# A change to a kernel

A Trainium2 kernel in raw Bass. Each change is traced through the code before it is run; then its result is given, and at the end why.

## The inputs

From the reference program:

~~~python
D_MODEL = 1024
BATCH = 1
SEQ = 512
DEPTH = 1
D_POOL = D_MODEL
POOL_GROUPS = 4
POOL_GROUP_DIM = D_POOL // POOL_GROUPS
POOL_WINDOWS = (2, 4, 8, 16)
D_MLSTM = D_MODEL
MLSTM_HEADS = 4
HEAD_DIM = D_MLSTM // MLSTM_HEADS
N_DIRS = 2
CONV_WIDTH = 5
CHUNK = 128
N_BRANCHES = 2
EPS = 1e-6
NEG_INIT = -1e30
SPLIT_SIZES = (D_POOL, D_POOL, D_MLSTM, D_MLSTM, D_MLSTM, D_MLSTM, D_MLSTM,
               2 * N_DIRS * MLSTM_HEADS, D_MODEL, D_MODEL)
D_IN = 2 * D_POOL + 5 * D_MLSTM + 2 * N_DIRS * MLSTM_HEADS + N_BRANCHES * D_MODEL
DEPTH_2 = 2
HEAD_DIM_2 = 64
A_Q_HEADS = 6
A_KV_HEADS = 2
WINDOW = 128
B_HEADS = 6
MOBA_BLOCK = 256
MOBA_TOPK = 3
MOBA_Q_CHUNK = 64
C_HEADS = 12
FOX_Q_BLOCK = 128
MEM_HEADS = 4
MEM_LEN = 256
EVEN_MIX = (A_Q_HEADS + B_HEADS + MEM_HEADS) * HEAD_DIM_2
ODD_MIX = (C_HEADS + MEM_HEADS) * HEAD_DIM_2
EVEN_IN = sum(EVEN_SPLIT)
ODD_IN = sum(ODD_SPLIT)
N_ALIBI = A_Q_HEADS + B_HEADS
NEG = -1e30
SCALE = HEAD_DIM_2 ** -0.5
def setup_inputs(seed=0):
    out = dict(first_inputs(seed))
    for name, value in second_inputs(seed + 1).items():
        if name != "x":
            out[name + "_2"] = value
    return out
def setup_inputs(seed=0):
    import zlib
    import numpy as np
    out = dict(_drawn_inputs(seed))
    spreads = {}
    factors = {'conv_qk_b': 8.0,
     'b_igate': 8.0,
     'e_norm_2': 8.0,
     'e_qk_norm_2': 8.0,
     'e_sinks_2': 5.937,
     'e_mem_norm_2': 8.0,
     'o_norm_2': 8.0,
     'o_qk_norm_2': 8.0,
     'o_mem_norm_2': 8.0}
    for name, (base, spread) in spreads.items():
        noise = np.random.default_rng([zlib.crc32(name.encode()), seed]).standard_normal(out[name].shape)
        drawn = base * np.exp(spread * noise) if base else spread * noise
        out[name] = __import__('jax').numpy.asarray(drawn.astype(out[name].dtype))
    for name, factor in factors.items():
        out[name] = (out[name] * factor).astype(out[name].dtype)
    return out
~~~

## The kernel

This version passes the check below. Parts that the changes do not touch are left out, as marked.

~~~python
from collections import namedtuple
from contextlib import ExitStack
import numpy as np
import concourse.bass as bass
from concourse import mybir
F32 = mybir.dt.float32
F32R = mybir.dt.float32r
BF16 = mybir.dt.bfloat16
ACT = mybir.ActivationFunctionType
ALU = mybir.AluOpType
AX = mybir.AxisListType
P = 128
D = 1024
KT = D // P
# ... lines 15 to 22 left out
FLOOR = -3e38
# ... lines 24 to 27 left out
UW = S + 2 * PAD
CW = S + TAPS - 1
VW = HD + 2
PROB_AT = {(0, 0): 0, (1, 0): 512, (0, 1): 640, (1, 1): 1024, (0, 2): 1280, (1, 2): 1536, (0, 3): 1920, (1, 3): 2048}
# ... lines 32 to 37 left out
MEM = 256
MT = MEM // P
# ... lines 40 to 45 left out
VC = {}
# ... lines 47 to 70 left out
def edge_constants():
    out = []
    for w in WINDOWS:
        for t0 in (0, S - PAD):
            for t in range(t0, t0 + PAD):
                lo, hi = max(t - w // 2, 0), min(t + w - 1 - w // 2, S - 1)
# ... lines 77 to 87 left out
        self.eng, self.sem, self.n = eng, sem, 0
# ... lines 89 to 92 left out
def hybrid_block_then_two_attention_layers(nc, A, vecs_d, consts_d, out):
    stack = ExitStack()
    with stack:
        base = (nc.sbuf_base + 63) // 64 * 64
        K = 1024
        def at(name, shape, offset, dt=F32):
            return nc.alloc_sbuf_tensor_at(name, shape, dt, offset=base + offset)
        def sem(name):
            return stack.enter_context(nc.semaphore(name))
        HT, OP, RAW, WHI, R0, R1, R2, R3, R4, CST = (
# ... lines 103 to 149 left out
        prob = at("prob", [P, PROB], OP)
        prob_lo = at("prob_lo", [P, PROB], OP, F32R)
        prob_mid = at("prob_mid_hi", [P, S], OP + 13 * K, F32R)
        prob_hi = [[at(f"prob_first_hi{h}", [P, 2 * S], first, F32R), prob_mid,
                    at(f"prob_last_hi{h}", [P, 2 * S], last, F32R)] for h, (first, last) in enumerate(places)]
        hrow = at("hrow", [P, TT, HD], OP + 16 * K)
        hfwd = at("hfwd", [P, 2, HD], OP + 10 * K)
        hsq = at("hsq", [P, HD], OP + 12 * K)
        gbT = at("gbT", [P, KT, S], R2)
        orow1 = at("orow1", [P, TT, D], R0)
        xagain = at("xagain", [P, TT, D], R1)
        gpost = at("gpost", [P, D], R2)
        junk = at("junk", [P, TT, S], R2 + 4 * K)
        memrow = at("memrow", [P, MT, D], R3)
        memn = at("memn", [P, MT, D], R3 + 8 * K)
        memT = [(at(f"memT_hi{i}", [P, KT, MEM], place, F32R), at(f"memT_lo{i}", [P, KT, MEM], place + 8 * K, F32R))
                for i, place in enumerate((OP, R1))]
        hn_sq, hn_rs, hn_hi, hn_lo = ([at(f"{n}{L}", [P, 2, S], place + 4 * i * K, dt) for L, place in enumerate((R3, OP + 16 * K))]
# ... lines 168 to 175 left out
        for name, ntile, vcols, voff in (("e", 12, 512, 24 * K), ("o", 14, 768, 28 * K)):
            LAYERS.append((at("qk_" + name, [P, ntile, S], R1), at("v_" + name, [P, TT, vcols], R1 + voff)))
        op_raw = at("op_raw", [P, KT, S], OP + 16 * K)
        half_sums = [(at(f"half_sum{n}_hi", [P, 4, UC], HT + 8 * n * K, F32R), at(f"half_sum{n}_lo", [P, 4, UC], HT + (8 * n + 4) * K, F32R))
                     for n in range(3)]
        sum_raw = at("sum_raw", [P, 4, UC], R0 + 12 * K)
        sum_less = [at("sum_less_e", [P, 4, UC], R1 + 16 * K), at("sum_less_o", [P, 4, UC], R1 + 20 * K)]
        w_keep = [at("w_keep_e", [P, SLOT], R3), at("w_keep_o", [P, SLOT], R1 + 12 * K)]
# ... lines 184 to 195 stand in the diff
        aux = stack.enter_context(nc.psum_tensor("aux", [P, 4, S], F32))
        def V(name, j=0, n=1):
            return vecs[:, VC[name] + j:VC[name] + j + n]
# ... lines 199 to 223 left out
        tr_hi = sem("tr_hi")
        tr_lo = sem("tr_lo")
# ... lines 226 to 259 left out
        zb_ready = sem("zb_ready")
        post_in = sem("post_in")
        post_ssq = sem("post_ssq")
# ... lines 263 to 268 stand in the diff
        ln_done = sem("ln_done")
        rs_ready = sem("rs_ready")
        hn_done = sem("hn_done")
# ... lines 272 to 301 left out
        y_read = sem("y_banks_read")
        s3_ready = sem("s3_by_pool")
        sum_ready = sem("half_sums_by_vector")
# ... lines 305 to 321 left out
        SEVEN = (0, 1)
        OUT = {L: plan["eo"[L] + "_out"] for L in SEVEN}
# ... lines 324 to 327 left out
        A11_B11, S3_T3, A12_B21, S2_T2, S1_T1, S4_B22, A22_T4 = range(7)
# ... lines 329 to 343 left out
        def wait_unit_done(eng, n):
            if n in OUT_UNITS:
# ... lines 346 to 348 left out
                else:
                    eng.wait_ge(acc_ready, 2 * (OUT[SEVEN[stage_]][1] + u - 4))
# ... lines 351 to 370 left out
        def wait_split(eng, n):
            if n in STAGED:
                eng.wait_ge(term_w_split, LATE * OUT_UNITS[n][0] + OUT_UNITS[n][1] - 2)
                return
            eng.wait_ge(w_split_pool if n in BY_POOL else w_split, splits(n))
# ... lines 376 to 383 left out
        def piece(d, j):
            lo, hi = (P * j, S) if d == 0 else (0, P * (j + 1))
            return lo, hi, slice(PROB_AT[d, j], PROB_AT[d, j] + hi - lo)
        def tr_bank(k):
            return aux[:, k % 4, :]
# ... lines 389 to 422 left out
        for L, q0 in enumerate((10, 12)):
# ... lines 424 to 431 left out
        NP = len(PAIRS[0])
        NQ = NP // 2
# ... lines 434 to 447 left out
        for L in range(2):
# ... lines 449 to 483 left out
        def _(sp):
# ... lines 485 to 591 left out
            stage("e_mem", wview(A["e_w_mem_kv_2"][0]), 0)
            n = plan["e_qk"][0]
            AQ, AK, AV, BQ, BK, BV, MQ, Z = E_COLS
            tiles = [(AQ + HD2 * j, AQ + HD2 * (j + 3)) for j in range(3)] + [AK]
# ... lines 596 to 601 stand in the diff
                for c, w, col in ((0, P, AV), (P, 3 * P, BV)):
                    sp.dma_start(raw4[:, n % SLOTS, :, c:c + w],
                                 E_IN[:, 4 * u:4 * u + 4, col:col + w]).then_inc(w_loaded[n % SLOTS], 16)
# ... lines 605 to 616 left out
            def stage_sevenfold(L, view):
                n, before, at_ = OUT[L][0], L * NP, SEVEN.index(L)
# ... lines 619 to 638 left out
                sp.wait_ge(acc_ready, 2 * (plan["eo"[L] + "_z"][1] + 4))
                stored_term(T2, w_late[:, :], late_in)
                sp.wait_ge(prT_ready, before + NP)
# ... lines 642 to 647 stand in the diff
            narrow(plan["o_f"][0], O_IN, CF, C_HEADS)
            n = plan["o_qk"][0]
            for u in range(6):
# ... lines 651 to 658 left out
            def spread(h):
                if h >= 3:
                    last = max(i for i, job in enumerate(JOBS[1]) if job.bias is not None and job.bias[1] == h - 3)
# ... lines 662 to 672 left out
            at_ = SEVEN.index(1)
            def store(rows, col):
                sp.dma_start(outv[:, rows, col:col + WIDE], xrow[:, rows, col:col + WIDE]).then_inc(stored, 16)
            sp.wait_ge(y_read, 2 * at_ + 2)
            store(slice(0, 2), 0)
            sp.wait_ge(z_read, 2 * at_ + 2)
# ... lines 679 to 687 left out
        def _(pool):
# ... lines 689 to 706 left out
            def split_narrow(n, width, groups):
# ... lines 708 to 714 left out
                hi = whi[:, slot, 0:KT * P].rearrange("p (k c) -> p k c", k=KT)
                lo = wlo[:, slot, 0:KT * P].rearrange("p (k c) -> p k c", k=KT)
# ... lines 717 to 725 left out
            for b in range(len(BATCHES)):
# ... lines 727 to 731 left out
                nc.gpsimd.tensor_tensor(b21, b21, b22, ALU.subtract).then_inc(terms_made, 1)
            for u in range(4):
                split(plan["e_z"][0] + u)
            def third_sum(L):
                for k in range(4):
# ... lines 737 to 740 left out
                    nc.gpsimd.tensor_tensor(op_lo[:, k, late], op_raw[:, k, late], op_hi[:, k, late].bitcast(F32),
                                            ALU.subtract).then_inc(s3_ready, 1)
            def out_weights(L):
# ... lines 744 to 747 left out
                wait_unit_done(pool, n + A12_B21 - SLOTS)
# ... lines 749 to 759 left out
            nc.gpsimd.tensor_tensor(both[:, :, 32:32 + C_HEADS], src, both[:, :, 0:C_HEADS].bitcast(F32),
                                    ALU.subtract).then_inc(w_split_pool, 1)
# ... lines 762 to 767 left out
        def _(act):
# ... lines 769 to 772 left out
            def weight_heads(upto):
                while seen["unit"] <= min(upto, UNITS - 1):
# ... lines 775 to 780 left out
                    if n in IN_HALVES:
                        nc.scalar.activation(whi[:, slot, 0:SLOT // 2], raw[:, slot, 0:SLOT // 2], ACT.Copy).then_inc(w_hi_half, 1)
# ... lines 783 to 785 left out
                    else:
                        nc.scalar.activation(whi[:, slot, :], raw[:, slot, :], ACT.Copy).then_inc(w_hi, 1)
            def weight_head_second_half(n):
                slot = n % SLOTS
                nc.scalar.activation(whi[:, slot, SLOT // 2:SLOT], raw[:, slot, SLOT // 2:SLOT], ACT.Copy).then_inc(w_hi, 1)
            def squares(src, dst, tiles, col, wait):
                for t in range(tiles):
                    wait(t)
                    square(src, dst, t, col)
                    root(col + t)
# ... lines 796 to 799 left out
            def root(c):
                act.wait_ge(rssq_ready, seen["rssq"])
                nc.scalar.activation(small[:, c:c + 1], small[:, c:c + 1], ACT.Sqrt, scale=1.0 / D,
                                     bias=small[:, 14:15]).then_inc(rsd_ready, 1)
            def heads_of_transposes(gain, dst, cols, bank=tr_bank, tiles=range(KT)):
                for k in tiles:
                    seen["tr"] += 1
# ... lines 807 to 812 stand in the diff
                nc.scalar.activation(dst, src, ACT.Copy).then_inc(hi_ready, 1)
            def evac(a, s, half, dst, func, **kw):
                act.wait_ge(acc_ready, a * 2 + 1 + half)
# ... lines 816 to 818 left out
            def stage(name, dst, func, bias=None):
                n0, a0, units = plan[name]
                act.wait_ge(acc_free, a0)
                for u in range(units):
                    for half in range(2):
                        j = u * 2 + half
                        kw = {} if bias is None else {"bias": V(bias[0], j + bias[1])}
# ... lines 826 to 835 left out
            heads_of_transposes("pre_g", ht_hi, S, first_bank)
            weight_heads(2)
            def softplus_of_minus_abs(src, tmp):
                step(nc.scalar.activation(tmp, src, ACT.Abs))
                step(nc.scalar.activation(tmp, tmp, ACT.Exp, scale=-1.0))
# ... lines 841 to 843 left out
            for u in range(units):
                for half in range(2):
                    evac(a0 + u, (a0 + u) % 2, half, uT[:, 2 * u + half:2 * u + half + 1, PAD:PAD + S], ACT.Copy)
# ... lines 847 to 865 left out
            for d in range(2):
                nc.scalar.activation(floorc[:, :, d, :], gmT[:, :, 1, d, 0:HEADS], ACT.Exp, scale=-1.0).then_inc(floor_ready, 1)
# ... lines 868 to 876 left out
            def qk_silu(u):
                for half in range(2):
                    j = u * 2 + half
                    act.wait_ge(conv_ready, j + 1)
                    nc.scalar.activation(qkT[:, j:j + 1, :], cacc[:, j % 4:j % 4 + 1, :], ACT.Silu,
                                         bias=V("conv_b", j)).then_inc(silu_ready, 1)
# ... lines 883 to 906 left out
            def heads_of_qk(h):
                for part, tiles in enumerate(heads_tiles(h)):
                    nc.scalar.activation(qk_hi[h][part][:], qkT[:, tiles, :], ACT.Copy).then_inc(qk_hi_ready, 1)
            def heads_of_probabilities(h):
                act.wait_ge(p_ready, TT * (h + 1))
                for c, (lo, hi) in enumerate(CHUNKS):
                    nc.scalar.activation(prob_hi[h][c][:], prob[:, lo:hi], ACT.Copy).then_inc(prob_hi_ready, 1)
# ... lines 914 to 919 left out
            def decays():
                for j in range(TT):
                    for d in range(2):
# ... lines 923 to 926 left out
                        nc.scalar.activation(tile, tile, ACT.Exp, scale=-1.0).then_inc(d_ready, 1)
# ... lines 928 to 930 left out
            for h in range(HEADS):
# ... lines 932 to 942 left out
                for t in range(TT):
# ... lines 944 to 951 left out
                    nc.scalar.activation(hfwd[:, t % 2, :], aux[:, b, 0:HD], ACT.Copy,
                                         scale=small[:, 16 + 2 * (t % 2):17 + 2 * (t % 2)]).then_inc(hf_ready, 1)
# ... lines 954 to 956 left out
                nc.scalar.activation(small[:, 8:12], small[:, 4:8], ACT.Exp, scale=-0.5).then_inc(hrs_ready, 1)
# ... lines 958 to 970 left out
            memv = A["mem_2"][0].rearrange("(t p) d -> p t d", p=P)
            act.dma_start(memrow[:], memv).then_inc(mem_in, 16)
            act.dma_start(masks2[:], consts_d[:, 2 * P + 2 * S:]).then_inc(masks2_in, 16)
            stage("gb", gbT, ACT.Sigmoid, ("b_merge", KT))
            squares(memrow, memn, MT, 20, lambda t: act.wait_ge(mem_in, 16))
# ... lines 976 to 981 left out
            act.dma_start(gpost[:], A["norm_post_g"][0:1, :].to_broadcast([P, D])).then_inc(post_in, 16)
# ... lines 983 to 991 left out
                square(xrow, xnrow, t, 0)
                root(t)
# ... lines 994 to 1002 stand in the diff
                act.wait_ge(post_ssq, TT + t + 1)
                nc.scalar.activation(small[:, 4 + t:5 + t], stats[:, 5, 2 * t + 1:2 * t + 2], ACT.Sqrt, scale=1.0 / D,
# ... lines 1005 to 1016 left out
            def head_norm_rsqrt(cols):
                n0 = seen["hn"]
                for n in (n0, n0 + 1):
# ... lines 1020 to 1022 left out
                    nc.scalar.activation(hn_rs[L][:, n % 2, 0:cols], aux[:, n % 2, 0:cols], ACT.Ln, scale=1.0 / HD2,
                                         bias=small[:, 14:15]).then_inc(ln_done, 1)
                for n in (n0, n0 + 1):
                    act.wait_ge(ln_done, n + 1)
                    nc.scalar.activation(hn_rs[L][:, n % 2, 0:cols], hn_rs[L][:, n % 2, 0:cols], ACT.Exp, scale=-0.5).then_inc(rs_ready, 1)
                seen["hn"] += 2
            def value_rows(a, dst, tiles, u):
                act.wait_ge(acc_free, a)
                for half in range(2):
                    act.wait_ge(acc_ready, 2 * a + 1 + half)
                    src = acc[:, 2 * (a % 2) + half, :]
                    if tiles == TT:
                        ins = nc.scalar.activation(dst[:, 2 * half:2 * half + 2, UC * u:UC * u + UC],
                                                   src.rearrange("p (t c) -> p t c", t=2), ACT.Copy)
# ... lines 1037 to 1041 left out
            for L, name in enumerate("eo"):
                qk, vv = LAYERS[L]
                hn_base = seen["hn"]
                def heads_of_parts(parts):
                    for part in parts:
                        hi, whole, _ = split_operand(L, part)
                        act.wait_ge(hn_done, hn_base + part.tile + (1 if part.kind == "m" else 3))
                        nc.scalar.activation(hi, whole, ACT.Copy).then_inc(part_hi_ready, 1)
# ... lines 1050 to 1092 left out
                def half_of_z(hu):
# ... lines 1094 to 1096 left out
                    nc.scalar.activation(zT[:, hu % 2, :], z_bank, ACT.Tanh, scale=0.5).then_inc(th_ready, 1)
                def probabilities_of(p):
                    if pairs[p][0].sink is not None:
# ... lines 1100 to 1103 left out
                        at_ = VC["sinks"] + pairs[p][0].sink
                        nc.scalar.activation(pr[:, pr_slot(p, 0):pr_slot(p, 0) + 2, pairs[p][0].keys],
                                             vecs[:, at_:at_ + A_HEADS // 2 + 1:A_HEADS // 2], ACT.Copy).then_inc(sink_ready, 1)
                    for e, job in enumerate(pairs[p]):
                        i = 2 * p + e
                        act.wait_ge(nm_ready, 2 * pairs_done + i + 1)
                        if e == 0 and job.sink is not None:
                            act.wait_ge(sink_ready, p + 1)
                        tile = pr[:, pr_slot(p, e), 0:job.keys + (job.sink is not None)]
                        if job.bias is None and pairs_done + p >= 3:
                            act.wait_ge(prT_ready, pairs_done + p - 2)
                        nc.scalar.activation(tile, tile if job.bias is not None else logit_bank(L, p, e)[:, 0:job.keys], ACT.Exp,
                                             scale=-1.0, bias=stats[:, 1, i:i + 1],
                                             accum_out=stats[:, 2, i:i + 1]).then_inc(pr_ready, 1)
                def normalised(p):
                    act.wait_ge(ri_ready, pairs_done + p + 1)
                    for e, job in enumerate(pairs[p]):
                        tile = pr[:, pr_slot(p, e), 0:job.keys]
                        nc.scalar.activation(tile, tile, ACT.Copy,
                                             scale=stats[:, 4, 2 * p + e:2 * p + e + 1]).then_inc(norm_ready, 1)
                def staged_weight_head(u):
                    n, at_ = OUT[L][0], SEVEN.index(L)
                    slot = (n + u) % SLOTS
                    wait_unit_done(act, n + u - SLOTS)
                    source, landed, count = {S2_T2: (w_late, late_in, 16 * at_ + 16),
                                             S1_T1: (w_again[L], again_in, 16 * at_ + 16),
                                             S4_B22: (w_mixed, mixed_in, 32 * at_ + 32),
                                             A22_T4: (w_keep[L], keep_in, 48 * at_ + 48)}[u]
                    act.wait_ge(landed, count)
                    nc.scalar.activation(whi[:, slot, :], source[:], ACT.Copy).then_inc(term_w_hi, 1)
                def half_sum_head(m, ks=slice(0, 4), sums=0):
                    act.wait_ge(sum_ready, 3 * SEVEN.index(L) + sums)
# ... lines 1136 to 1143 stand in the diff
                        normalised(2 * i - 1)
                    if i < NQ:
                        probabilities_of(2 * i)
                    if out_due(i) is not None:
# ... lines 1148 to 1152 left out
                    if i < NQ:
                        normalised(2 * i)
                        probabilities_of(2 * i + 1)
                pairs_done += NP
                half_sum_head(0, slice(3, 4), 2)
                half_sum_head(1, sums=2)
# ... lines 1159 to 1172 stand in the diff
            seen = {"rssq": 0, "rsd": 0, "tr": 0, "t": 0, "lo": 0, "hn": 0, "arg": 0, "unit": 0}
            v = nc.vector
            def weight_rests(upto):
                while seen["unit"] <= min(upto, UNITS - 1):
# ... lines 1177 to 1181 left out
                    if n in IN_HALVES:
                        dve.wait_ge(w_hi_half, IN_HALVES.index(n) + 1)
                        half = slice(0, SLOT // 2)
                        v.tensor_tensor(wlo[:, slot, half], raw[:, slot, half], whi[:, slot, half].bitcast(F32),
                                        ALU.subtract).then_inc(w_split_half, 1)
# ... lines 1187 to 1191 left out
                    v.tensor_tensor(wlo[:, slot, :], raw[:, slot, :], whi[:, slot, :].bitcast(F32),
                                    ALU.subtract).then_inc(w_split, 1)
            def weight_rest_second_half(n):
                slot, half = n % SLOTS, slice(SLOT // 2, SLOT)
                dve.wait_ge(w_hi, splits(n))
                v.tensor_tensor(wlo[:, slot, half], raw[:, slot, half], whi[:, slot, half].bitcast(F32),
                                ALU.subtract).then_inc(w_split, 1)
            def normalise(src, dst, tiles, col):
                for t in range(tiles):
                    scale_rows(src, dst, t, col)
            def scale_rows(src, dst, t, col):
# ... lines 1203 to 1206 left out
                v.tensor_scalar(dst[:, t, :], src[:, t, :], c, None, ALU.mult).then_inc(xn_ready, 1)
            def rests_of_transposes(gain, hi, lo, cols, bank=tr_bank, tiles=range(KT)):
                for k in tiles:
                    seen["tr"] += 1
# ... lines 1211 to 1216 stand in the diff
                v.tensor_tensor(lo, src, hi.bitcast(F32), ALU.subtract).then_inc(lo_ready, 1)
            def tile_written(ins):
                ins.then_inc(t_ready, 1)
# ... lines 1220 to 1231 left out
            v.tensor_scalar(factors[:], ident[:], small[:, 3:4], None, ALU.mult).then_inc(factors_ready, 1)
            dve.wait_ge(pre_gain_in, 16)
            rests_of_transposes("pre_g", ht_hi, ht_lo, S, first_bank)
            G = lambda i, lo=0, hi=64: grow[lo:hi, i, :]
# ... lines 1236 to 1238 left out
            at_ = VC["b_if"]
            v.tensor_scalar(G(0), gates_bank[0:64, :], vecs[0:64, at_:at_ + 1], None, ALU.add)
            v.tensor_scalar(G(1), gates_bank[64:128, :], vecs[64:128, at_:at_ + 1], None, ALU.add).then_inc(acc_free, 1)
# ... lines 1242 to 1245 left out
            for g, w in enumerate(WINDOWS):
                dve.wait_ge(acc_free, a0 + g + 1)
                for j in (2 * g, 2 * g + 1):
# ... lines 1249 to 1251 left out
                    cur, lo, hi, shift = 0, 1, UW, 1
                    while 2 * shift < w:
                        lo, hi = lo + shift, hi - shift
# ... lines 1255 to 1354 left out
            def decay_args(h, j):
                for d in range(2):
                    lo, hi, cols = piece(d, j)
# ... lines 1358 to 1360 left out
                    v.scalar_tensor_tensor(prob[:, cols], rowmax_all[:, d, lo:hi], gcol[:, j, d, h:h + 1],
                                           mask, ALU.subtract, ALU.max).then_inc(arg_ready, 1)
            def probabilities(h):
# ... lines 1364 to 1366 left out
                for j in range(TT):
# ... lines 1368 to 1370 left out
                    for d in range(2):
                        n = 2 * (TT * h + j) + d
                        lo, hi, cols = piece(d, j)
# ... lines 1374 to 1377 left out
            def rests_of_qk(h):
                for part, tiles in enumerate(heads_tiles(h)):
                    dve.wait_ge(qk_hi_ready, 2 * h + part + 1)
                    v.tensor_tensor(qk_lo[:, tiles, :], qkT[:, tiles, :], qk_hi[h][part][:].bitcast(F32),
                                    ALU.subtract).then_inc(qk_split, 1)
            def rests_of_probabilities(h):
                dve.wait_ge(p_ready, TT * (h + 1))
                for c, (lo, hi) in enumerate(CHUNKS):
                    dve.wait_ge(prob_hi_ready, len(CHUNKS) * h + c + 1)
                    v.tensor_tensor(prob_lo[:, lo:hi], prob[:, lo:hi], prob_hi[h][c][:].bitcast(F32),
                                    ALU.subtract).then_inc(prob_split, 1)
# ... lines 1389 to 1407 left out
            for h in range(HEADS):
                if 0 < h and h + 1 < HEADS:
                    rests_of_qk(h + 1)
                for t in range(TT):
# ... lines 1412 to 1421 left out
                    v.scalar_tensor_tensor(hrow[:, t, :], aux[:, b + 1, 0:HD], small[:, c + 1:c + 2], hfwd[:, t % 2, :],
                                           ALU.mult, ALU.add).then_inc(hb_ready, 1)
# ... lines 1424 to 1451 left out
            normalise(memrow, memn, MT, 20)
            n0, a0, units = plan["pb"]
            dve.wait_ge(acc_free, a0)
            for u in range(units):
                for half in range(2):
                    j = 2 * u + half
                    dve.wait_ge(acc_ready, 2 * (a0 + u) + 1 + half)
                    ins = v.tensor_tensor(gbT[:, j, :], acc[:, 2 * ((a0 + u) % 2) + half, :], gbT[:, j, :], ALU.mult)
# ... lines 1460 to 1474 left out
            def gain(c, t):
                dve.wait_ge(post_ssq, TT * c + t + 1)
                cols = slice(WIDE * c, WIDE * c + WIDE)
                ins = v.tensor_tensor(orow1[:, t, cols], wide_bank(a0, t), gpost[:, cols], ALU.mult)
                if t % 2:
                    ins.then_inc(acc_free, 1)
            weight_rests(n0 + 3)
            for t in range(TT):
# ... lines 1483 to 1491 stand in the diff
                if t % 2:
                    dve.wait_ge(acc_free, a0 + 3 + t // 2)
                step(v.reciprocal(small[:, 4 + t:5 + t], small[:, 4 + t:5 + t]))
                v.scalar_tensor_tensor(xrow[:, t, :], orow1[:, t, :], small[:, 4 + t:5 + t], xagain[:, t, :],
                                       ALU.mult, ALU.add).then_inc(x_rows, 1)
# ... lines 1497 to 1510 left out
            def head_norm_split(half, cols):
# ... lines 1512 to 1515 left out
                v.tensor_tensor(hn_lo[L][:, n % 2, 0:cols], hn_sq[L][:, n % 2, 0:cols], hn_hi[L][:, n % 2, 0:cols].bitcast(F32),
                                ALU.subtract).then_inc(sq_split, 1)
            def head_norm_scale(n, a, dst, gain):
                dve.wait_ge(acc_free, a + 1)
                dve.wait_ge(rs_ready, n + 1)
                v.scalar_tensor_tensor(dst, dst, gain, hn_rs[L][:, n % 2, 0:dst.shape[-1]],
                                       ALU.mult, ALU.mult).then_inc(hn_done, 1)
            done = 0
            for L, name in enumerate("eo"):
# ... lines 1525 to 1559 left out
                def rests_of_parts(parts):
                    for part in parts:
                        hi, whole, lo = split_operand(L, part)
                        dve.wait_ge(part_hi_ready, split_number(L, part))
                        v.tensor_tensor(lo, whole, hi.bitcast(F32), ALU.subtract).then_inc(part_split, 1)
# ... lines 1565 to 1590 left out
                def biased(p, e):
# ... lines 1592 to 1595 left out
                    kind, h, slope = job.bias
                    least = stats[:, 1, 2 * p + e:2 * p + e + 1]
                    scale, start = 1.0, -FLOOR
# ... lines 1599 to 1602 left out
                    else:
                        full = masks2[:, 0:S] if kind == "dist" else masks2[:, S + P:S + P + 2 * WIN]
                        bias = full[:, full.shape[-1] - job.keys:]
                        scale = slope
# ... lines 1607 to 1649 left out
                def half_sum_rest(m, ks=slice(0, 4), part=0):
                    dve.wait_ge(sum_hi, 4 * SEVEN.index(L) + part)
                    hi, lo = half_sums[m]
                    v.tensor_tensor(lo[:, ks, :], (sum_less[L], sum_raw, sum_less[L])[m][:, ks, :], hi[:, ks, :].bitcast(F32),
                                    ALU.subtract).then_inc(sum_split, 1)
                def staged_weight_rest(u):
                    at_ = SEVEN.index(L)
                    slot = (OUT[L][0] + u) % SLOTS
                    source = {S2_T2: w_late, S1_T1: w_again[L], S4_B22: w_mixed, A22_T4: w_keep[L]}[u]
                    dve.wait_ge(term_w_hi, LATE * at_ + u - 2)
                    v.tensor_tensor(wlo[:, slot, :], source[:], whi[:, slot, :].bitcast(F32),
                                    ALU.subtract).then_inc(term_w_split, 1)
# ... lines 1662 to 1670 left out
                def y_into_rows(e):
                    at_ = SEVEN.index(L)
                    dve.wait_ge(term_ready, TERMS * at_ + 2 * A12_B21 + e + 1)
                    dve.wait_ge(x_read, X_READS * at_ + e + 1)
                    into_rows(aux[:, e, :], e, 0).then_inc(y_read, 1)
                for i in range(NQ + 2):
                    A, B = 2 * i, 2 * i + 1
                    if i == NQ + 1 and L in SEVEN:
                        first_sums(range(3)).then_inc(sum_ready, 1)
# ... lines 1680 to 1696 left out
                    if out_due(i) is not None:
                        gated_out(out_due(i))
                    if 1 <= i <= NQ:
                        turned(A - 2)
                    if i < NQ:
                        reciprocals(A)
                    if i < NQ:
                        if pairs[B][0].bias is None:
# ... lines 1705 to 1708 left out
                    if out_due(i) is not None:
                        j, cols = out_due(i), y_cols(L, out_due(i))
                        if L in SEVEN and j == KT - 1:
                            first_sums((3,)).then_inc(sum_ready, 1)
                        rest(y_tile(L, j)[:, cols], op_hi[:, j, cols], op_lo[:, j, cols])
                done += NP
                def out_by_seven():
                    at_, a = SEVEN.index(L), OUT[L][1]
                    half_sum_rest(0, slice(3, 4), 2)
                    dve.wait_ge(sum_split, 4 * at_ + 2)
                    for k in range(4):
                        ins = v.tensor_tensor(sum_less[L][:, k, :], y_tile(L, k + 4)[:, 0:UC], sum_less[L][:, k, :], ALU.subtract)
                    ins.then_inc(sum_ready, 1)
# ... lines 1722 to 1725 left out
                    x_into_rows(S2_T2, 1, 3, 0)
                    staged_weight_rest(S4_B22)
# ... lines 1728 to 1742 stand in the diff
                        if L:
                            if e:
                                ins.then_inc(rows_done, 1)
                        elif e == 0:
                            ins.then_inc(x_rows, 1)
                            weight_rests(plan["o_mem"][0])
                        else:
# ... lines 1750 to 1756 stand in the diff
                        dve.wait_ge(acc_ready, 2 * (a + 1) + e + 1)
                        dve.wait_ge(x_read, X_READS * at_ + 3 + e)
# ... lines 1759 to 1763 left out
                        else:
# ... lines 1765 to 1768 left out
                            weight_rests(plan["o_mem"][0] + 1)
# ... lines 1770 to 1772 left out
        def _(pe):
            seen = {"xn": 0, "tr": 0, "hn": 0}
# ... lines 1775 to 1850 left out
            def next_tile(before, k):
# ... lines 1852 to 1855 left out
                pe.wait_ge(tr_lo, before + k + 1)
            def memory_transposes(tiles):
                if tiles[0] == 0:
                    seen["xn"] += MT
                    pe.wait_ge(xn_ready, seen["xn"])
                for k in tiles:
                    pe.wait_ge(tr_lo, seen["tr"] - 3)
                    for t in range(MT):
                        ins = nc.tensor.transpose(aux[:, k % 4, P * t:P * t + P], memn[:, t, P * k:P * k + P], ident[:])
                    ins.then_inc(tr_ready, 1)
                    seen["tr"] += 1
# ... lines 1867 to 1885 left out
            def gates_of_rest(k):
                pe.wait_ge(tr_lo, k + 1)
                return mm(gates_bank, whi[:, 0, P * k:P * k + P], ht_lo[:, k, :], start=False, stop=k == KT - 1)
            for k in range(KT):
                pe.wait_ge(tr_hi, k + 1)
# ... lines 1891 to 1958 left out
            def values(h):
# ... lines 1960 to 1962 left out
                for t in range(TT):
                    if t >= 2:
                        pe.wait_ge(hb_ready, TT * h + t - 1)
                    for d in range(2):
                        keys = range(0, t + 1) if d == 0 else range(t, TT)
                        for j in keys:
                            out_ = aux[:, 2 * (t % 2) + d, 0:VW]
                            at_ = PROB_AT[d, j] + P * (t - j if d == 0 else t)
# ... lines 1971 to 2019 left out
                mm(aux[:, n % 2, 0:cols], bones_r[:], hn_lo[L][:, n % 2, 0:cols], start=False, stop=True).then_inc(ssq_ready, 1)
                seen["hn"] += 1
# ... lines 2022 to 2030 stand in the diff
                    for t in tiles:
                        seen["xn"] += 1
# ... lines 2033 to 2039 left out
                for t in range(MT):
                    if t:
                        first_transposes(range(TT))
                    for k in range(KT):
                        c = k * UC
                        ins = product(acc[:, 2 * (a % 2) + t, 0:UC], memT[L][0][:, k, P * t:P * t + P],
                                      memT[L][1][:, k, P * t:P * t + P], whi[:, n % SLOTS, c:c + UC],
                                      wlo[:, n % SLOTS, c:c + UC], k == 0, k == KT - 1)
                    ins.then_inc(acc_ready, 1)
                split_before = seen["tr"]
                seen["tr"] += KT
# ... lines 2051 to 2112 left out
                def term(L, u, e, ks=range(4)):
                    n, a, _ = OUT[L]
                    bank = {A12_B21: aux[:, e, :], S3_T3: z_pair_bank(L, e), A22_T4: z_pair_bank(L, e)}.get(u, x_bank(L, e))
                    slot, opens = (n + u) % SLOTS, u in (A11_B11, S3_T3, A12_B21)
                    for k in ks:
                        if u in (S2_T2, S1_T1, S4_B22):
                            hi, lo = half_sums[(S2_T2, S1_T1, S4_B22).index(u)]
                            at_, tile = slice(P * e, P * e + P), k
                        else:
                            hi, lo = op_hi, op_lo
                            first = UC if u in (S3_T3, A22_T4) else 0
                            at_, tile = slice(first + P * e, first + P * e + P), k + (4 if u in (A12_B21, A22_T4) else 0)
                        w = slice(WIDE * k, WIDE * k + WIDE)
                        mm(bank, hi[:, tile, at_], whi[:, slot, w], start=opens and k == 0, stop=False, skip_group_check=True)
                        mm(bank, lo[:, tile, at_], whi[:, slot, w], start=False, stop=False, skip_group_check=True)
                        ins = mm(bank, hi[:, tile, at_], wlo[:, slot, w], start=False, stop=k == 3, skip_group_check=True)
                    if ks[-1] == 3:
                        ins.then_inc(acc_ready if u in (S4_B22, A22_T4) else term_ready, 1)
                def later_terms(L):
                    n, at_ = OUT[L][0], SEVEN.index(L)
                    term(L, S3_T3, 1)
                    wait_split(pe, n + A12_B21)
                    for k in range(4):
                        pe.wait_ge(lo_ready, 32 + 8 * L + k + 5)
                        for e in range(2):
                            term(L, A12_B21, e, (k,))
                    for m, u in enumerate((S2_T2, S1_T1, S4_B22)):
                        wait_split(pe, n + u)
                        for e in range(2):
                            pe.wait_ge(x_read, X_READS * at_ + 2 * m + e + 1)
                            if m == 0 and e == 0:
                                pe.wait_ge(sum_split, 4 * at_ + 1)
                                term(L, u, e, range(3))
                                pe.wait_ge(sum_split, 4 * at_ + 2)
                                term(L, u, e, (3,))
# ... lines 2148 to 2161 stand in the diff
                n_out, a_out, _ = plan[name + "_out"]
                pe.wait_ge(acc_free, plan[name + "_z"][1] - 1)
                pe.wait_ge(hn_done, seen["hn"])
                def logits(p):
                    first = pairs[p][0]
                    forget = first.bias is not None and first.bias[0] == "forget"
# ... lines 2168 to 2182 left out
                def banks_free(p):
                    if p == 1:
                        pe.wait_ge(acc_free, plan[name + "_z"][1])
                    if p >= 2:
                        pe.wait_ge(nm_ready if pairs[p - 2][0].bias is not None else pr_ready, 2 * (done + p - 1))
                def triangles(p):
                    if pairs[p][0].bias is None or pairs[p][0].bias[0] != "forget":
# ... lines 2190 to 2305 left out
~~~

## The check

Each version is built for the chip and then run in the instruction-level simulator with its race detector on. The run must end, and the outputs must be finite and agree with the reference within bounds. A version can fail by a data race, a semaphore race, a deadlock, NaN or inf, wrong values, a read of memory that it has not written, or a refusal by the build. The simulator fills memory that was never written with NaN and refuses most reads of bytes that still belong to an earlier tile.

## Change 1, to the kernel above

~~~diff
--- before.py
+++ after.py
@@ -184,12 +184,13 @@
         w_again = [at("w_again_e", [P, SLOT], R1 + 24 * K), at("w_again_o", [P, SLOT], R1 + 28 * K)]
         w_late = at("w_late", [P, SLOT], HT + 16 * K)
         term_parts = at("term_parts", [P, 2, 4, WIDE], R0)
-        memrow_again = at("memrow_again", [P, MT, D], HT + 24 * K)
+        memT_o = [at("memT_o_hi", [P, KT, MEM], OP + 16 * K, F32R), at("memT_o_lo", [P, KT, MEM], OP + 24 * K, F32R)]
         w_mixed = at("w_mixed", [P, SLOT], R0 + 4 * K)
         qk_parts_lo = [at("qk_e_lo", [P, 12, S], R1, F32R), at("qk_o_lo", [P, 14, S], R1, F32R)]
         mk_lo = at("mk_lo", [P, 2, MEM], CST + 9 * K, F32R)
         T1, T3, T4, T2 = range(4)
         terms_dram = nc.dram_tensor("weight_terms", (2, 4, P, 4, WIDE), F32, kind="Internal").ap()
+        memT_dram = nc.dram_tensor("memory_of_last_layer", (2, P, KT, MEM), F32, kind="Internal").ap()
         rowmax_dram = nc.dram_tensor("rowmax_rows", (64, S), F32, kind="Internal").ap()
         csum_dram = nc.dram_tensor("csum_rows", (C_HEADS, S), F32, kind="Internal").ap()
         acc = stack.enter_context(nc.psum_tensor("acc", [P, 4, S], F32))
@@ -263,6 +264,9 @@
         post_bias = sem("post_bias")
         post_sd = sem("post_sd")
         mem_in = sem("mem_in")
+        mem_o_hi = sem("memory_of_last_layer_hi")
+        mem_o_out = sem("memory_of_last_layer_stored")
+        mem_o_in = sem("memory_of_last_layer_back")
         sq_ready = sem("sq_ready")
         sq_split = sem("sq_split")
         ssq_ready = sem("ssq_ready")
@@ -596,6 +600,10 @@
             tiles += [BQ + P * j for j in range(3)] + [BK + P * j for j in range(3)] + [MQ, MQ + P]
             for u in range(6):
                 halves(n + u, E_IN, tiles[2 * u:2 * u + 2])
+                if u == 0:
+                    sp.wait_ge(tr_lo, 2 * KT)
+                    for i in range(2):
+                        sp.dma_start(memT_dram[i], memT_o[i][:].bitcast(F32)).then_inc(mem_o_out, 16)
             for u in range(2):
                 n = plan["e_v"][0] + u
                 slot_free(n)
@@ -642,6 +650,11 @@
                 quarter(L, view, quarters_of(w_mixed), WIDE, 1, mixed_in)
                 wait_split(sp, n + A12_B21)
                 stored_term(T4, keep[:, :], keep_in)
+                if L == 0:
+                    sp.wait_ge(sum_ready, 3)
+                    sp.wait_ge(mem_o_out, 32)
+                    for i in range(2):
+                        sp.dma_start(memT[1][i][:].bitcast(F32), memT_dram[i]).then_inc(mem_o_in, 16)
             stage_sevenfold(0, wview(A["e_w_out_2"][0]))
             stage("o_mem", wview(A["o_w_mem_kv_2"][0]), 0)
             CQ, CK, CV, CF, MQ, Z = O_COLS
@@ -807,6 +820,11 @@
                     act.wait_ge(tr_ready, seen["tr"])
                     nc.scalar.activation(dst[:, k, :], bank(k)[:, 0:cols], ACT.Copy,
                                          scale=V(gain, k)).then_inc(tr_hi, 1)
+            def heads_of_memory(tiles):
+                for k in tiles:
+                    heads_of_transposes("e_mem", memT[0][0], MEM, tiles=(k,))
+                    nc.scalar.activation(memT_o[0][:, k, :], tr_bank(k)[:, 0:MEM], ACT.Copy,
+                                         scale=V("o_mem", k)).then_inc(mem_o_hi, 1)
             def head(src, dst):
                 seen["hi"] += 1
                 act.wait_ge(t_ready, seen["hi"])
@@ -994,9 +1012,9 @@
             weight_heads(n0 + 3)
             for t in range(TT):
                 post_square(0, t)
-            heads_of_transposes("e_mem", memT[0][0], MEM, tiles=range(4))
+            heads_of_memory(range(4))
             weight_heads(n0 + 4)
-            heads_of_transposes("e_mem", memT[0][0], MEM, tiles=range(4, KT))
+            heads_of_memory(range(4, KT))
             for t in range(TT):
                 post_square(1, t)
                 act.wait_ge(post_bias, t + 1)
@@ -1136,8 +1154,6 @@
                     nc.scalar.activation(half_sums[m][0][:, ks, :], (sum_less[L], sum_raw, sum_less[L])[m][:, ks, :],
                                          ACT.Copy).then_inc(sum_hi, 1)
                 for i in range(NQ + 2):
-                    if L == 0 and i == NQ + 1:
-                        act.dma_start(memrow_again[:], memv).then_inc(mem_in, 16)
                     if z_due(i) is not None:
                         half_of_z(z_due(i))
                     if 1 <= i <= NQ:
@@ -1159,14 +1175,9 @@
                 staged_weight_head(S1_T1)
                 half_sum_head(2, sums=3)
                 staged_weight_head(S4_B22)
-                if L == 0:
-                    wait_split(act, OUT[L][0] + A12_B21)
-                    squares(memrow_again, memn, MT, 20, lambda t: act.wait_ge(mem_in, 32))
                 staged_weight_head(A22_T4)
                 if L == 0:
-                    heads_of_transposes("o_mem", memT[1][0], MEM, tiles=range(4))
                     weight_heads(plan["o_mem"][0])
-                    heads_of_transposes("o_mem", memT[1][0], MEM, tiles=range(4, KT))
         @block.vector
         def _(dve):
             step = Steps(dve, dve_step)
@@ -1211,6 +1222,14 @@
                     dve.wait_ge(tr_hi, seen["tr"])
                     v.scalar_tensor_tensor(lo[:, k, :], bank(k)[:, 0:cols], V(gain, k),
                                            hi[:, k, :].bitcast(F32), ALU.mult, ALU.subtract).then_inc(tr_lo, 1)
+            def rests_of_memory(tiles):
+                for k in tiles:
+                    for kept, gain, (hi, lo) in ((mem_o_hi, "o_mem", memT_o), (tr_hi, "e_mem", memT[0])):
+                        dve.wait_ge(kept, seen["tr"] - KT + 1 if kept is mem_o_hi else seen["tr"] + 1)
+                        ins = v.scalar_tensor_tensor(lo[:, k, :], tr_bank(k)[:, 0:MEM], V(gain, k),
+                                                     hi[:, k, :].bitcast(F32), ALU.mult, ALU.subtract)
+                    ins.then_inc(tr_lo, 1)
+                    seen["tr"] += 1
             def rest(src, hi, lo):
                 seen["lo"] += 1
                 dve.wait_ge(hi_ready, seen["lo"])
@@ -1483,9 +1502,9 @@
                 gain(0, t)
                 part = stats[:, 5, 2 * t:2 * t + 1]
                 v.tensor_scalar(part, part, 1.0 / D, EPS, ALU.mult, ALU.add).then_inc(post_bias, 1)
-            rests_of_transposes("e_mem", *memT[0], MEM, tiles=range(4))
+            rests_of_memory(range(4))
             weight_rests(n0 + 4)
-            rests_of_transposes("e_mem", *memT[0], MEM, tiles=range(4, KT))
+            rests_of_memory(range(4, KT))
             for t in range(TT):
                 gain(1, t)
                 dve.wait_ge(post_sd, t + 1)
@@ -1728,15 +1747,11 @@
                     x_into_rows(S1_T1, 0, 2, 1)
                     staged_weight_rest(A22_T4)
                     x_into_rows(S1_T1, 1, 3, 1)
-                    if L == 0:
-                        normalise(memrow_again, memn, MT, 20)
                     for e in range(2):
                         y_into_rows(e)
                     for e in range(2):
                         dve.wait_ge(x_read, X_READS * at_ + 5 + e)
                         z_into_rows(e)
-                    if L == 0:
-                        rests_of_transposes("o_mem", *memT[1], MEM, tiles=range(4))
                     for e in range(2):
                         dve.wait_ge(acc_ready, 2 * a + e + 1)
                         ins = into_rows(x_bank(L, e), e, 1)
@@ -1750,7 +1765,6 @@
                             ins.then_inc(acc_free, 1)
                             dve.wait_ge(acc_free, a + 1)
                             dve.sem_inc(x_rows, 1)
-                            rests_of_transposes("o_mem", *memT[1], MEM, tiles=range(4, KT))
                             scale_rows(xrow, xnrow, 0, 0)
                             scale_rows(xrow, xnrow, 1, 0)
                     for e in range(2):
@@ -2022,9 +2036,11 @@
             done = 0
             for L, name in enumerate("eo"):
                 qk, vv = LAYERS[L]
-                pe.wait_ge(tr_lo, seen["tr"])
                 if L == 0:
+                    pe.wait_ge(tr_lo, seen["tr"])
                     pe.wait_ge(consts_r_ready, 1)
+                else:
+                    pe.wait_ge(mem_o_in, 32)
                 n0, a0, _ = plan[name + "_mem"]
                 by_channels(n0, a0, n0 % SLOTS, a0 % 2, *memT[L], MEM)
                 def first_transposes(tiles):
@@ -2148,14 +2164,9 @@
                             else:
                                 pe.wait_ge(sum_split, 4 * at_ + m + 2)
                                 term(L, u, e)
-                    if L == 0:
-                        pe.wait_ge(y_read, 2 * at_ + 2)
-                        memory_transposes(range(4))
                     wait_split(pe, n + A22_T4)
                     pe.wait_ge(z_read, 2 * at_ + 1)
                     term(L, A22_T4, 0)
-                    if L == 0:
-                        memory_transposes(range(4, KT))
                     pe.wait_ge(z_read, 2 * at_ + 2)
                     term(L, A22_T4, 1)
                 pairs = PAIRS[L]
~~~

### Trace

1. The diff in order.
 - `memT_o` (hi at OP+16K, lo at OP+24K, F32R) replaces `memrow_again` at HT+24K.
 - `memT_dram` is a new Internal tensor of shape (2, P, KT, MEM).
 - Semaphores `mem_o_hi`, `mem_o_out`, `mem_o_in` are new.
 - SP waits `tr_lo` 2*KT after the first e_qk unit, then stores both halves of `memT_o`, each adding 16 to `mem_o_out`.
 - In `stage_sevenfold(0)` SP waits `sum_ready` 3 and `mem_o_out` 32, then loads `memT[1]` (R1..R1+16K), adding to `mem_o_in`.
 - ACT gains `heads_of_memory`, DVE gains `rests_of_memory`.
 - ACT loses the second memory load, squares and head transposes. DVE loses the matching normalise and rests.
 - PE waits `mem_o_in` 32 for L=1 instead of `tr_lo`, and loses both `memory_transposes` calls at the end of layer 0 along with their `y_read` wait.

2. Sizes. KT*MEM*4 = 8*256*4 = 8192 bytes, so `memT_o` covers OP+16K..OP+32K and `memT[0]` covers OP..OP+16K. They are disjoint. `op_raw` is `[P, KT, S]` at OP+16K, 16 KiB per partition, so it covers exactly the bytes of `memT_o`. Its lifetimes are taken up in steps 8 to 10.

3. Do ACT and DVE meet in one PSUM bank? For k=0 ACT reads bank 0 twice: e_mem gives `tr_hi` 9, o_mem gives `mem_o_hi` 1. DVE first waits `mem_o_hi` at seen["tr"]-KT+1 = 8-8+1 = 1, which is later than both ACT reads, then `tr_hi` 9. For k=4 the waits are 5 and 13; for k=7 they are 8 and 16. ACT has left the bank each time. PE reuses bank 0 at k=4 after `tr_lo` 12-3 = 9, which DVE raises on its second read of k=0. The PSUM skill page names even two readers as a collision; these waits keep the two apart.

4. Counters. `tr_lo` is 8 after the first normalisation and 16 after the memory, so SP's wait for 2*KT means both o_mem halves are written. The unincremented DVE instruction precedes the incremented one on a strict FIFO. `mem_o_hi` 8 precedes it. Two stores give `mem_o_out` 32 and two loads give `mem_o_in` 32, both waited at full value. For the removed blocks, ACT loses its squares, DVE its normalise and rests, PE its xn and tr counts. The printed counters fall together on both sides, and `split_before = seen["tr"]` follows.

5. Does SP block itself? `tr_lo` 16 needs memory transposes, and weights through `n0 + 4`, staged before e_qk. `sum_ready` 3 comes from DVE's third increment in `out_by_seven`, which needs `sum_split` and ACT's half sums. SP has already issued the mixed quarters and the T4 load by then. No printed link leads back to the o_mem load that follows.

6. Is R1..R1+16K free for the reload? `qk_e` tiles 0 to 7 lie there. Third `sum_ready` follows the whole pair loop and the reads of `y_tile(L, k + 4)`. The last logits precede their softmax, and therefore that point. `sum_less_e` is at R1+16K and `w_again_e` at R1+24K, both outside. PE gets the bytes through `mem_o_in` 32. The removed `y_read` wait is covered: DVE runs `y_into_rows` before `z_into_rows`, and PE still waits `z_read` 2*at_+2. The F32R tiles return as a bit-exact copy of bytes already rounded when first written; any build rule on this is not stated by the Trainium skill.

7. Was OP+16K free when `memT_o` was first written? ACT's write follows `tr_ready`, and `memT[0]` in the same group already depended on transposes coming behind the previous output product. PE matmuls complete in program order. The placement of the first block's low operand is left out, but the same order covers it.

8. When is OP+16K free again? The stores are
 `sp.dma_start(memT_dram[i], memT_o[i][:].bitcast(F32)).then_inc(mem_o_out, 16)`.
 They read 16 KiB per partition after issue. The only wait on `mem_o_out` is SP's, placed after `stored_term(T4, keep[:, :], keep_in)` and after `sum_ready` 3. As the semaphore is new, no unchanged line can wait on it.

9. Who writes these bytes in layer 0? `third_sum(L)` on Pool reads `op_raw[:, k, late]` and raises `s3_ready`; those values must be produced during the attention loop of the same layer. The loop's outputs land before the A12_B21 term and before the last sums. So the layer-0 writes of `op_raw` come ahead of `sum_ready` 3, while the only completion wait is behind it. The producer's own line is left out, but the read by name shows that the bytes must be written for layer 0.

10. Could another wait order it indirectly? Compute engines wait on `w_loaded` of later SP loads for e_qk and e_v. Those loads are issued after the stores, but the DMA skill page says that completion is not FIFO per issuing engine and that only the full completion count shows a transfer finished. PE's `mem_o_in` wait is in layer 1. So nothing printed orders the stores' SBUF reads before the `op_raw` writes. The real gap in time is long, so the values would probably be right; the order is nevertheless missing.

11. The DRAM side is ordered: SP waits `mem_o_out` 32 before it reads `memT_dram`. The source side is not.

12. Forecast. The bank sharing, counters, reload of R1 and waits of PE come out sound. The fault met first is the unguarded reuse of OP+16K..32K: the store reads `memT_o` while layer 0 may write `op_raw` there, with no wait on `mem_o_out` in between. A data race is expected. The reservation is that the writer's lines are left out and that a detector might count one queue's DMAs as ordered.

Verdict before the run: it fails with a data race (chance of passing: 42 in 100).

### Result

The version passed the check.

## Why change 1 passed

A near version read memory that it had not written, or went out of bounds:

~~~text
RuntimeError: Attempt to read data for sbuf tensor memT_o_both_169 (id: 126) accessed memory that's potentially conflicting with
  - memT_o_hi_167 (line 99, 
~~~

From that version to this one:

~~~diff
--- before.py
+++ after.py
@@ -186,6 +186,4 @@
         term_parts = at("term_parts", [P, 2, 4, WIDE], R0)
         memT_o = [at("memT_o_hi", [P, KT, MEM], OP + 16 * K, F32R), at("memT_o_lo", [P, KT, MEM], OP + 24 * K, F32R)]
-        memT_o_both = at("memT_o_both", [P, 2 * KT * MEM], OP + 16 * K)
-        memT_back = at("memT_back", [P, 2 * KT * MEM], R1)
         w_mixed = at("w_mixed", [P, SLOT], R0 + 4 * K)
         qk_parts_lo = [at("qk_e_lo", [P, 12, S], R1, F32R), at("qk_o_lo", [P, 14, S], R1, F32R)]
@@ -193,5 +191,5 @@
         T1, T3, T4, T2 = range(4)
         terms_dram = nc.dram_tensor("weight_terms", (2, 4, P, 4, WIDE), F32, kind="Internal").ap()
-        memT_dram = nc.dram_tensor("memory_of_last_layer", (P, 2 * KT * MEM), F32, kind="Internal").ap()
+        memT_dram = nc.dram_tensor("memory_of_last_layer", (2, P, KT, MEM), F32, kind="Internal").ap()
         rowmax_dram = nc.dram_tensor("rowmax_rows", (64, S), F32, kind="Internal").ap()
         csum_dram = nc.dram_tensor("csum_rows", (C_HEADS, S), F32, kind="Internal").ap()
@@ -605,5 +603,6 @@
                 if u == 0:
                     sp.wait_ge(tr_lo, 2 * KT)
-                    sp.dma_start(memT_dram, memT_o_both[:]).then_inc(mem_o_out, 16)
+                    for i in range(2):
+                        sp.dma_start(memT_dram[i], memT_o[i][:].bitcast(F32)).then_inc(mem_o_out, 16)
             for u in range(2):
                 n = plan["e_v"][0] + u
@@ -654,6 +653,7 @@
                 if L == 0:
                     sp.wait_ge(sum_ready, 3)
-                    sp.wait_ge(mem_o_out, 16)
-                    sp.dma_start(memT_back[:], memT_dram).then_inc(mem_o_in, 16)
+                    sp.wait_ge(mem_o_out, 32)
+                    for i in range(2):
+                        sp.dma_start(memT[1][i][:].bitcast(F32), memT_dram[i]).then_inc(mem_o_in, 16)
             stage_sevenfold(0, wview(A["e_w_out_2"][0]))
             stage("o_mem", wview(A["o_w_mem_kv_2"][0]), 0)
@@ -2041,5 +2041,5 @@
                     pe.wait_ge(consts_r_ready, 1)
                 else:
-                    pe.wait_ge(mem_o_in, 16)
+                    pe.wait_ge(mem_o_in, 32)
                 n0, a0, _ = plan[name + "_mem"]
                 by_channels(n0, a0, n0 % SLOTS, a0 % 2, *memT[L], MEM)
~~~

The easiest place to break was the pair of names over `OP + 16 * K`. ACT and DVE write the split memory as `memT_o_hi` and `memT_o_lo`. The near version read both through a third tensor, `memT_o_both`, and the message refuses that read as potentially conflicting with `memT_o_hi`. Here each store reads the writer's own tensor: `sp.dma_start(memT_dram[i], memT_o[i][:].bitcast(F32))`. The reload likewise writes `memT[1][i][:].bitcast(F32)`, the tensors PE reads. The near run stopped at the store, so the reload through `memT_back` was not run to a verdict. The rule comes from the message and from the check's ban on bytes that belong to another tile.

Counts follow the split: two stores raise `mem_o_out` to 32, two loads raise `mem_o_in` to 32, and both waits ask for 32. `sp.wait_ge(tr_lo, 2 * KT)` puts both producers before the stores, and `sp.wait_ge(sum_ready, 3)` holds back the reload into R1.

For the reuse by `op_raw`, no wait on `mem_o_out` comes first. Likely the detector accepted the route through the later SP loads for `e_v`, whose results the attention needs. The DMA page's caveat, that completion is not FIFO per issuing engine, concerns writes and a later DMA on fewer engines. Within one queue of one SDMA engine it says that when a later descriptor completes, an earlier one has finished reading. These stores and the later `e_v` loads come from one issuer and span 128 partitions, so they should use the same 16 engines, and a full count on such a load then covers the stores' SBUF reads. That the `op_raw` writer depends on such a load is inferred, since its lines are left out.

The trace in hindsight. Step 10 went wrong. "So nothing printed orders the stores' SBUF reads before the `op_raw` writes" applied the DMA page's completion caveat to a hazard that it does not cover: what must end before the `op_raw` writes is the stores' read of SBUF, and the page grants the end of earlier reads on the same engine and queue. Step 12 built its forecast of a race on this. The printed code has a long route: after the stores, SP issues the `e_v` loads with `then_inc(w_loaded[n % SLOTS], 16)`, and layer-0 outputs need those weights. Step 10 found this route but gave it too little weight. The page's caveat did not establish a race, in the simulator or on the chip.

No step asked under which name the stores read. Step 6 touched only the reload's F32R typing. Comparing `memT_o[i][:].bitcast(F32)` with the `memT_o[0][:, k, :]` write would have closed the risk that the near version met.

Step 7 closed first use of OP+16K with "the same order covers it", quoting no line for the earlier readers of that range. The bank waits in step 3 and the counts in step 4 recount correctly. The second doubt of the trace, the reuse by `op_raw`, is in the passing version unchanged.

To carry over. When a change parks data in reused SBUF and moves it by DMA, check that each DMA names the same tensor as the writer or reader, then that each wait equals the number of DMAs times 16. To reuse a DMA's source, ask whether a later full count on the same queue and engines already shows that its reads are over.
